# A change to a kernel

A Trainium2 kernel in Tile for eight cores. Each change is traced through the code before it is run; then its result is given, and at the end why.

## The inputs

From the reference program:

~~~python
D_MODEL = 1024
BATCH = 1
SEQ = 1024
DEPTH = 2
GRID_W = 64
CTX_LEN = 256
CONV_DIM = 1024
CONV_WIDTH = 3
MLSTM_HEADS = 4
MLSTM_HEAD_DIM = 256
MLSTM_DIM = MLSTM_HEADS * MLSTM_HEAD_DIM
MLSTM_CHUNK = 64
MLSTM_K_SCALE = MLSTM_HEAD_DIM ** -0.5
NEG_INIT = -1e30
MLA_HEADS = 16
QK_NOPE_DIM = 128
QK_ROPE_DIM = 64
V_HEAD_DIM = 128
Q_LORA_RANK = 384
KV_LORA_RANK = 256
MLA_DIM = MLA_HEADS * V_HEAD_DIM
MLA_SCALE = (QK_NOPE_DIM + QK_ROPE_DIM) ** -0.5
ROPE_BASE = 10000.0
Q_BLOCK = 128
EVEN_IN_SIZES = (CONV_DIM, CONV_DIM, CONV_DIM, CONV_DIM, MLSTM_DIM, MLSTM_DIM, MLSTM_DIM, MLSTM_DIM, MLSTM_DIM, 4 * MLSTM_HEADS)
EVEN_IN_DIM = 4 * CONV_DIM + 5 * MLSTM_DIM + 4 * MLSTM_HEADS
EVEN_MIX_DIM = CONV_DIM + MLSTM_DIM
ODD_IN_SIZES = (Q_LORA_RANK, KV_LORA_RANK, QK_ROPE_DIM, MLA_DIM)
ODD_IN_DIM = Q_LORA_RANK + KV_LORA_RANK + QK_ROPE_DIM + MLA_DIM
N_EVEN = (DEPTH + 1) // 2
N_ODD = DEPTH // 2
LN_EPS = 1e-5
RMS_EPS = 1e-6
_drawn_inputs = setup_float32
def setup_float32(seed: int = 0) -> dict:
    key = jax.random.key(0)
    ks = jax.random.split(key, 20)
    def nrm(k, shape, s):
        return jax.random.normal(k, shape, jnp.float32) * s
    i_bias = nrm(ks[10], (N_EVEN, 2, 1, MLSTM_HEADS), 0.1)
    f_bias = jnp.linspace(3.0, 6.0, MLSTM_HEADS, dtype=jnp.float32) + nrm(ks[11], (N_EVEN, 2, 1, MLSTM_HEADS), 0.1)
    return {
        'x': nrm(ks[0], (BATCH, SEQ, D_MODEL), 1.0),
        'c': nrm(ks[1], (BATCH, D_MODEL), 1.0),
        'ctx': nrm(ks[2], (BATCH, CTX_LEN, D_MODEL), 1.0),
        'c_ctx': nrm(ks[3], (D_MODEL,), 1.0),
        'mod_w': nrm(ks[4], (DEPTH, D_MODEL, 3 * D_MODEL), 0.5 * D_MODEL ** -0.5),
        'mod_b': nrm(ks[5], (DEPTH, 3 * D_MODEL), 0.01),
        'ln_g': 1.0 + nrm(ks[6], (DEPTH, D_MODEL), 0.01),
        'ln_b': nrm(ks[7], (DEPTH, D_MODEL), 0.01),
        'ev_w_in': nrm(ks[8], (N_EVEN, D_MODEL, EVEN_IN_DIM), D_MODEL ** -0.5),
        'ev_conv_w': nrm(ks[9], (N_EVEN, CONV_WIDTH, CONV_DIM), CONV_WIDTH ** -0.5),
        'ev_gate_b': jnp.concatenate([i_bias, f_bias], axis=2).reshape(N_EVEN, 4 * MLSTM_HEADS),
        'ev_w_out': nrm(ks[12], (N_EVEN, EVEN_MIX_DIM, D_MODEL), DEEPNORM_BETA * EVEN_MIX_DIM ** -0.5),
        'od_w_in': nrm(ks[13], (N_ODD, D_MODEL, ODD_IN_DIM), D_MODEL ** -0.5),
        'od_q_norm': 1.0 + nrm(ks[14], (N_ODD, Q_LORA_RANK), 0.01),
        'od_w_uq': nrm(ks[15], (N_ODD, Q_LORA_RANK, MLA_HEADS * (QK_NOPE_DIM + QK_ROPE_DIM)), Q_LORA_RANK ** -0.5),
        'od_kv_norm': 1.0 + nrm(ks[16], (N_ODD, KV_LORA_RANK), 0.01),
        'od_w_ukv': nrm(ks[17], (N_ODD, KV_LORA_RANK, MLA_HEADS * (QK_NOPE_DIM + V_HEAD_DIM)), KV_LORA_RANK ** -0.5),
        'od_w_out': nrm(ks[18], (N_ODD, MLA_DIM, D_MODEL), DEEPNORM_BETA * MLA_DIM ** -0.5),
    }
def setup_float32(seed=0):
    import zlib
    import numpy as np
    out = dict(_drawn_inputs(seed))
    spreads = {}
    factors = {'ln_g': 4.055,
     'ln_b': 4.193,
     'od_w_in': 2.99,
     'od_q_norm': 8.0,
     'od_w_uq': 8.0,
     'od_kv_norm': 8.0,
     'od_w_ukv': 2.959,
     'od_w_out': 3.004}
    for name, (base, spread) in spreads.items():
        noise = np.random.default_rng([zlib.crc32(name.encode()), seed]).standard_normal(out[name].shape)
        drawn = base * np.exp(spread * noise) if base else spread * noise
        out[name] = __import__('jax').numpy.asarray(drawn.astype(out[name].dtype))
    for name, factor in factors.items():
        out[name] = (out[name] * factor).astype(out[name].dtype)
    return out
def setup_inputs():
    return {k: jnp.asarray(v).astype(jnp.bfloat16) for k, v in setup_float32(0).items()}
~~~

## The kernel

This version passes the check below. Parts that the changes do not touch are left out, as marked.

~~~python
import math
import numpy as np
import concourse.bass as bass
from concourse import mybir
from concourse.kernels.custom_comms.mesh import (
    tile_mesh_allgather_device,
    tile_mesh_alltoall_device,
)
F32 = mybir.dt.float32
F32R = mybir.dt.float32r
F16 = mybir.dt.float16
BF = mybir.dt.bfloat16
AF = mybir.ActivationFunctionType
ALU = mybir.AluOpType
AX = mybir.AxisListType
GROUPS = [list(range(8))]
ALPHA = 4 ** 0.25
LN_EPS = 1e-5
RMS_EPS = 1e-6
MLA_SCALE = 192 ** -0.5
DBG = None
def input_shard_spec():
    a = ("core_a", "core_b", "hbm")
    return {
        "mod_w": (None, None, a),
        "mod_b": (None, a),
        "ev_conv_w": (None, None, a),
        "od_w_uq": (None, None, a),
        "od_w_ukv": (None, None, a),
    }
def dbg(name, ap):
    if DBG is not None:
        DBG(name, ap)
def const_tables():
    p = np.arange(128)
    ident = np.eye(128, dtype=np.float32)
    lower = (p[:, None] <= p[None, :]).astype(np.float32)
    upper = (p[:, None] >= p[None, :]).astype(np.float32)
    ones = np.ones((128, 128), np.float32)
    m0 = np.where(p[:, None] <= p[None, :], 0.0, 1e30).astype(np.float32)
    m1 = np.where(p[:, None] >= p[None, :], 0.0, 1e30).astype(np.float32)
    sel = np.zeros((128, 256), np.float32)
    sel[0, :128] = sel[2, :128] = 1.0
    sel[1, 128:] = sel[3, 128:] = 1.0
    return np.concatenate([ident, lower, upper, ones, m0, m1, sel], axis=1)
def bf16_bits(a):
    return (np.ascontiguousarray(a, np.float32).view(np.uint32) >> 16).astype(np.uint16)
def rope_tables():
    n = 1024
    t = np.arange(n)
    row = (t // 64).astype(np.float32)
    col = (t % 64).astype(np.float32)
    inv = (np.float32(10000.0) ** (-np.arange(16, dtype=np.float32) / np.float32(16))).astype(np.float32)
    ang = np.concatenate([row[:, None] * inv, col[:, None] * inv], axis=-1)
    return np.cos(ang).astype(np.float32), np.sin(ang).astype(np.float32)
def kernel(tc, ins, outs):
    nc = tc.nc
    V, S, G, T = nc.vector, nc.scalar, nc.gpsimd, nc.tensor
    SY = nc.sync
# ... lines 60 to 66 left out
    for pp in range(128):
# ... lines 68 to 70 left out
    q_tab = nc.inline_tensor(qtab * np.float32(MLA_SCALE), name="q_tab")
    def dma(out, in_, eng=None):
        return (eng or SY).dma_start(out=out, in_=in_)
    def ring(p):
        return tc.sbuf_pool(name=p, bufs=1, reuse_waits="tile")
    K_cm = tc.sbuf_pool(name="keep", bufs=1, side="left")
    K = K_cm.__enter__()
    srow = K.tile([64, 128], BF, name="srow")
    idf = K.tile([128, 128], F32, name="idf")
    ct = K.tile([128, 5 * 128 + 256], F32, name="ct")
    ident = idf[:]
    tri0, tri1 = ct[:, 0:128], ct[:, 128:256]
    ones = ct[:, 256:384]
    msk = [ct[:, 384:512], ct[:, 512:640]]
    sel = [ct[0:4, 640:768], ct[0:4, 768:896]]
    identb = K.tile([128, 128], BF, name="identb")
    ident16 = K.tile([128, 128], F16, name="ident16")
    onesb = K.tile([128, 128], BF, name="onesb")
    onesr = K.tile([128, 128], F32R, name="onesr")
    gb16 = K.tile([128, 16], BF, name="gb16")
    scol = K.tile([128, 46], F32, name="scol")
    srow2 = K.tile([64, 128], BF, name="srow2")
    mods = [K.tile([128, 8, 6], F32, name=f"mods{l}") for l in range(2)]
    sc1 = [K.tile([128, 8, 2], F32, name=f"sc1_{l}") for l in range(2)]
    xoA = K.tile([128, 8, 160], F32, name="xoA")
    mixr = [K.tile([128, 8, 160], F16, name=f"mixr{i}") for i in range(2)]
    wout = K.tile([128, 16, 1024], BF, name="wout")
    U_cm = tc.sbuf_pool(name="u", bufs=1, side="right")
    U = U_cm.__enter__()
    uhi = U.tile([128, 8, 1284], F16, name="uhi")
    wev = [U.tile([128, 8, 128], BF, name=f"wev{i}") for i in range(10)]
    wvg = U.tile([128, 8, 132], BF, name="wvg")
    wg16 = U.tile([128, 8, 16], BF, name="wg16")
    A_cm = tc.sbuf_pool(name="st1", bufs=1, side="left")
    A = A_cm.__enter__()
    q32 = A.tile([128, 1280], F32, name="q32")
    k32 = A.tile([128, 1280], F32, name="k32")
    q16 = A.tile([128, 2, 1280], F16, name="q16")
    k16 = A.tile([128, 2, 1280], F16, name="k16")
    v16 = A.tile([128, 10, 128], F16, name="v16")
    gts = A.tile([128, 2, 10, 2], F32, name="gts")
    mixc = A.tile([128, 8, 160], F16, name="mixc")
    mixm = A.tile([128, 8, 160], F16, name="mixm")
    gate = A.tile([128, 1280], F16, name="gate")
    bcol = A.tile([128, 10, 2], F32, name="bcol")
    btmp = A.tile([128, 10, 4], F32, name="btmp")
    hb = A.tile([128, 10, 2], F32, name="hb")
    PP_cm = tc.psum_pool(name="pp", bufs=1)
    PP = PP_cm.__enter__()
    def pw(dt=F32, n=512):
        return PP.tile([128, n], dt, name="w", bufs=3)
    def ps_(dt=F32, n=512):
        return PP.tile([128, n], dt, name="s", bufs=2)
    def sm(shape, dt=F32):
        return PP.tile(shape, dt, name="sm", bufs=1)
    B_cm = tc.sbuf_pool(name="st0", bufs=1, side="left")
    B = B_cm.__enter__()
    xT = B.tile([128, 8, 1280], BF, name="xT")
    modw = [B.tile([128, 8, 384], BF, name=f"modw{l}") for l in range(2)]
# ... lines 130 to 139 left out
    for n in range(5):
        t = B.tile([128, 2, 1024], BF, name="xn", bufs=4)
# ... lines 142 to 147 left out
    SECS = [(4, pid), (5, pid), (4, poth), (5, poth), (1, pid), (2, pid), (0, pid), (3, pid), (7, pid), (8, pid)]
    def load_wev(i):
        sec, off = SECS[i]
        dma(wev[i][:], wsrc[:, :, bass.ds(sec * 1024 + off * 128, 128)])
# ... lines 152 to 158 left out
    xo = B.tile([128, 2, 1024], BF, name="xn", bufs=4)
# ... lines 160 to 168 left out
    ulo = B.tile([128, 8, 1284], F16, name="ulo")
    head = pid_v // 2
    gb = A.tile([128, 4], F32, name="gb")
# ... lines 172 to 179 left out
    pst = sm([128, 64], BF)
    T.transpose(pst[:, 0:22], srow[0:22, :], identb[0:22, 0:22])
    V.tensor_copy(scol[:, 0:22], pst[:, 0:22])
    th = B.tile([128, 16], F32, name="th")
    S.activation(th[:], scol[:, 0:16], AF.Tanh, scale=0.5)
    sl = B.tile([128, 16], F32, name="sl")
    V.scalar_tensor_tensor(sl[:], th[:], 1.0, scol[:, 0:16], ALU.add, ALU.mult)
    V.tensor_single_scalar(sl[:], sl[:], 0.5, ALU.mult)
    crhs = B.tile([128, 8, 4], F16, name="crhs")
# ... lines 189 to 191 left out
    def mod_layer(l):
# ... lines 193 to 197 left out
        t = B.tile([128, 3, 4], F32, name=f"modt{l}")
        V.tensor_copy(t[:], ps[:])
        m = B.tile([128, 3, 2], F32, name=f"modm{l}")
# ... lines 201 to 219 left out
    CH = ((1, 0, 256), (0, 256, 768), (0, 768, 1280))
    V.tensor_copy(uhi[:, :, 0:2], mv0[:, 0:8, :])
    V.tensor_tensor(uhi[:, :, 2:4], mv0[:, 0:8, :], uhi[:, :, 0:2], ALU.subtract)
    for ci, (v, a, b) in enumerate(CH):
        for k in range(8):
            s_ = sc1[0][:, k, v : v + 1]
            if k % 4 == 3:
                S.activation(uhi[:, k, 4 + a : 4 + b], xT[:, k, a:b], AF.Copy, scale=s_)
            else:
                V.tensor_single_scalar(uhi[:, k, 4 + a : 4 + b], xT[:, k, a:b], s_, ALU.mult)
    def lows(ci):
        v, a, b = CH[ci]
        for k in range(8):
            s_ = sc1[0][:, k, v : v + 1]
            V.scalar_tensor_tensor(
                ulo[:, k, 4 + a : 4 + b], xT[:, k, a:b], s_, uhi[:, k, 4 + a : 4 + b], ALU.mult, ALU.subtract
            )
    def wide(i, precise, evac):
        for ci, (v, a, b) in enumerate(CH):
            ps = pw()
            c0, c1 = (0, 260) if ci == 0 else (a + 4, b + 4)
            for k in range(8):
                T.matmul(
                    ps[:, 0 : c1 - c0], wev[i][:, k], uhi[:, k, c0:c1], start=(k == 0), stop=(k == 7), skip_group_check=True,
                )
            o = 4 if ci == 0 else 0
            if precise:
                for k in range(8):
                    T.matmul(
                        ps[:, o : o + b - a], wev[i][:, k], ulo[:, k, a + 4 : b + 4], start=False, stop=(k == 7),
                        skip_group_check=True,
                    )
            if ci == 0:
                V.tensor_copy(btmp[:, i, :], ps[:, 0:4])
                V.tensor_tensor(bcol[:, i, :], btmp[:, i, 0:2], btmp[:, i, 2:4], ALU.add)
            evac(v, a, b, ps[:, o : o + b - a], bcol[:, i, v : v + 1])
# ... lines 256 to 261 left out
    bias_v = A.tile([128, 2, 132], F32, name="bias_v")
# ... lines 263 to 265 left out
    brow = A.tile([4, 132], F32, name="brow")
# ... lines 267 to 274 left out
    for n in range(10):
# ... lines 276 to 278 left out
        for k in range(8):
            T.matmul(pv[:], uhi[:, k, ts], wvg[:, k, :], start=(k == 0), stop=(k == 7))
        for k in range(8):
            T.matmul(
                pv[:, 128:132], ulo[:, k, ts], wvg[:, k, 128:132], start=False, stop=(k == 7), skip_group_check=True
            )
        V.tensor_tensor(v16[:, n, :], pv[:, 0:128], bias_v[:, v, 0:128], ALU.add)
        for d in range(2):
            V.tensor_tensor(
                gts[:, d, seqpos[d][n], :], pv[:, 128 + d : 132 : 2], bias_v[:, v, 128 + d : 132 : 2], ALU.add
            )
    f_ = gts[:, :, :, 1]
    i_ = gts[:, :, :, 0]
    ab = A.tile([128, 2, 10], F32, name="ab")
    V.scalar_tensor_tensor(ab[:], f_, -1.0, f_, ALU.mult, ALU.max)
    S.activation(ab[:], ab[:], AF.Exp, scale=-1.0)
    S.activation(ab[:], ab[:], AF.Ln, bias=1.0)
    lf = A.tile([128, 2, 10], F32, name="lf")
    V.scalar_tensor_tensor(lf[:], f_, 0.0, ab[:], ALU.min, ALU.subtract)
    pf = sm([128, 2, 2, 10])
    T.matmul(pf[:, 0, 0, :], tri0, lf[:, 0, :], start=True, stop=True)
    T.matmul(pf[:, 0, 1, :], tri1, lf[:, 1, :], start=True, stop=True)
    T.matmul(pf[:, 1, :, :], ones, lf[:, :, :], start=True, stop=True)
    tot = A.tile([128, 2, 10], F32, name="tot")
    V.tensor_copy(tot[:], pf[:, 1])
    Fc = A.tile([128, 2, 10], F32, name="Fc")
# ... lines 305 to 308 left out
    ac = A.tile([128, 2, 10], F32, name="ac")
    V.tensor_tensor(ac[:], i_, Fc[:], ALU.subtract)
    def split(src, n, nm):
        parts = []
        cur = src
        for p_ in range(n):
            h = A.tile([128, 2, 10], BF, name=f"{nm}{p_}")
            V.tensor_copy(h[:], cur[:])
            parts.append(h)
            if p_ < n - 1:
                nx = A.tile([128, 2, 10], F32, name=f"{nm}r{p_}")
                V.tensor_tensor(nx[:], cur[:], h[:], ALU.subtract)
                cur = nx
        return parts
    ap = split(ac, 3, "as")
    def ev_q(v, a, b, p, bc):
        V.tensor_scalar(q32[:, a:b], p, bc, 0.0625, ALU.add, ALU.mult)
        S.copy(q16[:, 0, a:b], q32[:, a:b])
    def ev_k(v, a, b, p, bc):
        S.activation(k32[:, a:b], p, AF.Identity, bias=bc)
        V.tensor_copy(k16[:, 0, a:b], k32[:, a:b])
# ... lines 330 to 340 left out
    for k in range(8):
        po = sm([128, 160], BF)
        T.transpose(po[:, 0:32], xo[0:32, 0, k * 128 : k * 128 + 128], identb[0:32, 0:32])
        T.transpose(po[:, 32:160], xo[:, 1, k * 128 : k * 128 + 128], identb[:])
        S.activation(xoA[:, k], po[:], AF.Copy, scale=ALPHA)
    B_cm.__exit__(None, None, None)
    M_cm = tc.sbuf_pool(name="ml", bufs=1, side="left", reuse_waits="tile")
    M = M_cm.__enter__()
    neg = M.tile([128, 1], F32, name="neg")
    V.memset(neg[:], -1e30)
    Gb = [M.tile([128, 1280], F32, name=f"Gb{d}") for d in range(2)]
    gcol = M.tile([128, 2, 10], F32, name="gcol")
    Wd = [[None] * 10 for _ in range(2)]
    PIECES = (
        [[(0, 512)], [(512, 1024)], [(1024, 1280)]],
        [[(0, 256), (1024, 1280)], [(512, 1024)], [(256, 512)]],
    )
    den_in = M.tile([128, 2, 10], F32, name="den_in")
    for d in range(2):
        g = Gb[d]
        As = M.tile([128, 1280], F32, name="As")
        Dc = M.tile([128, 1280], F32, name="Dc")
        nn = As
        qh = M.tile([128, 1280], BF, name="qh")
        ql = M.tile([128, 1280], BF, name="ql")
        init = neg[:]
        ninit = 0.0
        for group in PIECES[d]:
            pa = ps_()
            c = 0
            for a, b in group:
                for t in range(a // 128, b // 128):
                    for p_ in range(3):
                        T.matmul(
                            pa[:, c + t * 128 - a : c + t * 128 - a + 128],
                            ap[p_][:, d, seqpos[d][t] : seqpos[d][t] + 1].to_broadcast([128, 128]),
                            identb[:], start=(p_ == 0), stop=(p_ == 2), skip_group_check=True,
                        )
# ... lines 379 to 396 left out
                else:
# ... lines 398 to 400 left out
                    elif b == 1280:
                        G.tensor_tensor(Dc[:, a : b - 1], g[:, a + 1 : b], g[:, a : b - 1], ALU.subtract)
                        G.tensor_tensor(Dc[:, b - 1 : b], g[:, 0:1], g[:, b - 1 : b], ALU.subtract)
                    else:
                        G.tensor_tensor(Dc[:, a:b], g[:, a + 1 : b + 1], g[:, a:b], ALU.subtract)
                S.activation(Dc[:, a:b], Dc[:, a:b], AF.Exp)
                G.tensor_tensor(As[:, a:b], As[:, a:b], k32[:, a:b], ALU.mult)
                if d == 0:
                    V.tensor_tensor_scan(nn[:, a:b], Dc[:, a:b], As[:, a:b], ninit, ALU.mult, ALU.add)
                    ninit = nn[:, b - 1 : b]
                else:
                    V.tensor_tensor_scan(nn[:, rv], Dc[:, rv], As[:, rv], ninit, ALU.mult, ALU.add)
                    ninit = nn[:, a : a + 1]
                qn = M.tile([128, 512], F32, name="qn", bufs=2)
                n_ = b - a
                G.tensor_tensor(qn[:, 0:n_], nn[:, a:b], q32[:, a:b], ALU.mult)
                S.copy(qh[:, a:b], qn[:, 0:n_])
                G.tensor_tensor(ql[:, a:b], qn[:, 0:n_], qh[:, a:b], ALU.subtract)
        pd = sm([128, 10])
        for t in range(10):
            for p_, x in enumerate((qh, ql)):
                T.matmul(
                    pd[:, t : t + 1], x[:, t * 128 : t * 128 + 128], onesb[:, 0:1], start=(p_ == 0), stop=(p_ == 1),
                    skip_group_check=True,
                )
        V.tensor_copy(den_in[:, d], pd[:])
        for j in range(10):
            ab_ = ac[:, d, seqpos[d][j] : seqpos[d][j] + 1]
            if d == 0:
                lo, hi = j * 128, 1280
                rng = [((j + 1) * 128, 1280)] if j < 9 else []
            elif j >= 2:
                lo, hi = 256, j * 128 + 128
                rng = [(256, j * 128)] if j > 2 else []
            else:
                lo, hi = 0, 1280
                rng = [(256, 1280)] + ([(0, 128)] if j == 1 else [])
            w = M.tile([128, hi - lo], F16, name=f"W{d}_{j}")
            Wd[d][j] = (w, lo)
            for x0, x1 in rng:
                S.activation(w[:, x0 - lo : x1 - lo], g[:, x0:x1], AF.Exp, bias=ab_, scale=-1.0)
            dt_ = M.tile([128, 128], F32, name="dtmp", bufs=2)
            V.scalar_tensor_tensor(dt_[:], g[:, j * 128 : j * 128 + 128], ab_, msk[d], ALU.subtract, ALU.add)
            S.activation(w[:, j * 128 - lo : j * 128 + 128 - lo], dt_[:], AF.Exp, scale=-1.0)
    dall = M.tile([128, 8, 20], F32, name="dall")
    tile_mesh_allgather_device(
        tc, dall[:], den_in[:].rearrange("p d b -> p (d b)"), "R p f -> S p R f", replica_groups=GROUPS
    )
    for d in range(2):
        for t in range(10):
            gj = M.tile([128, 128], F32, name="dtmp", bufs=2)
            V.scalar_tensor_tensor(
                gj[:], Gb[d][:, t * 128 : t * 128 + 128], 1.0, ident, ALU.mult, ALU.mult, accum_out=gcol[:, d, t : t + 1]
            )
    em = M.tile([128, 2, 10], F32, name="em")
    V.tensor_tensor(em[:, 0], Fc[:, 0], gcol[:, 0], ALU.add)
    V.tensor_tensor(em[:, 1, 0:2], Fc[:, 1, 1::-1], gcol[:, 1, 0:2], ALU.add)
    V.tensor_tensor(em[:, 1, 2:10], Fc[:, 1, 9:1:-1], gcol[:, 1, 2:10], ALU.add)
    S.activation(em[:], em[:], AF.Exp, scale=-1.0)
    dbg("Gb0", Gb[0][:])
    dbg("Gb1", Gb[1][:])
    dsum = M.tile([128, 2, 10], F32, name="dsum")
    dv = dsum[:].rearrange("p d b -> p (d b)")
    dpair = M.tile([128, 2, 20], F32, name="dpair")
    V.tensor_copy(dpair[:], dall[:, bass.ds(head * 2, 2), :])
    V.tensor_tensor(dv, dpair[:, 0, :], dpair[:, 1, :], ALU.add)
    V.scalar_tensor_tensor(dsum[:], dsum[:], -1.0, dsum[:], ALU.mult, ALU.max)
    V.tensor_tensor(dsum[:], dsum[:], em[:], ALU.max)
    V.reciprocal(dsum[:], dsum[:])
    V.tensor_single_scalar(dsum[:], dsum[:], 0.25, ALU.mult)
    dbg("rec", dsum[:])
    rp = split(dsum, 2, "rs")
    hs = []
    for t0, t1 in ((0, 256), (256, 768), (768, 1280)):
        ph = [PP.tile([128, 512], F32, name=f"ph{d}", bufs=1) for d in range(2)]
        js = list(range(2)) if t0 == 0 else list(range(10))
        use = {}
        for d in range(2):
# ... lines 479 to 491 left out
        for j in js:
# ... lines 493 to 501 left out
            for d in range(2):
                if not us[d]:
                    continue
                x0, x1 = us[d]
                w, lo = Wd[d][j]
                Pt = M.tile([128, 512], F16, name="Pt", bufs=3)
                V.tensor_tensor(Pt[:, 0 : x1 - x0], pS[:, x0 - t0 : x1 - t0], w[:, x0 - lo : x1 - lo], ALU.mult)
                last = j == max(use[d])
                T.matmul(
                    ph[d][:, x0 - t0 : x1 - t0], v16[:, j, :], Pt[:, 0 : x1 - x0],
                    start=first[d], stop=last, skip_group_check=True,
                )
                first[d] = False
        n = t1 - t0
        hh = M.tile([128, 512], F16, name=f"hh{t0}")
        h1 = M.tile([128, 512], F16, name="h1")
        for d in range(2):
            pr = sm([128, 512])
            for t in range(t0 // 128, t1 // 128):
                for p_ in range(2):
                    T.matmul(
                        pr[:, t * 128 - t0 : t * 128 - t0 + 128], rp[p_][:, d, t : t + 1].to_broadcast([128, 128]),
                        identb[:], start=(p_ == 0), stop=(p_ == 1), skip_group_check=True,
                    )
            rb = M.tile([128, 512], F32, name="rb", bufs=2)
            S.copy(rb[:, 0:n], pr[:, 0:n])
            V.tensor_tensor((hh, h1)[d][:, 0:n], ph[d][:, 0:n], rb[:, 0:n], ALU.mult)
        V.tensor_tensor(hh[:, 0:n], hh[:, 0:n], h1[:, 0:n], ALU.add)
        hs.append(hh)
    pst = sm([128, 64], BF)
    T.transpose(pst[:, 0:24], srow2[0:24, :], identb[0:24, 0:24])
    V.tensor_copy(scol[:, 22:46], pst[:, 0:24])
    lng0, lnb0, cwc, qnc, kvnc = scol[:, 22:30], scol[:, 30:38], scol[:, 38:41], scol[:, 41:44], scol[:, 44:46]
    cw5 = A.tile([128, 3], F32, name="cw5")
    V.tensor_single_scalar(cw5[:], cwc, 0.5, ALU.mult)
    c16 = A.tile([128, 1280], F16, name="c16")
    pp = A.tile([128, 1283], F16, name="pp")
    G.memset(pp[:], 0.0)
    wide(4, False, lambda v, a, b, p, bc: S.activation(c16[:, a:b], p, AF.Identity, bias=bc))
    def ev_x(v, a, b, p, bc):
        o = 1 if v else 2
        V.scalar_tensor_tensor(pp[:, a + o : b + o], p, bc, c16[:, a:b], ALU.add, ALU.mult)
    wide(5, False, ev_x)
    cvo = A.tile([128, 1281], F16, name="cvo")
    V.tensor_single_scalar(cvo[:], pp[:, 1:1282], cw5[:, 1:2], ALU.mult)
    V.scalar_tensor_tensor(cvo[:], pp[:, 0:1281], cw5[:, 0:1], cvo[:], ALU.mult, ALU.add)
    V.scalar_tensor_tensor(cvo[:], pp[:, 2:1283], cw5[:, 2:3], cvo[:], ALU.mult, ALU.add)
    bc16 = A.tile([128, 1280], F16, name="c16")
    def ev_b(v, a, b, p, bc):
        o = 0 if v else 1
        V.scalar_tensor_tensor(bc16[:, a:b], p, bc, cvo[:, a + o : b + o], ALU.add, ALU.mult)
    wide(6, False, ev_b)
    def th_half(i, out):
        def f(v, a, b, p, bc):
            V.tensor_single_scalar(hb[:, i, v : v + 1], bc, 0.5, ALU.mult)
            S.activation(out[:, a:b], p, AF.Tanh, bias=hb[:, i, v : v + 1], scale=0.5)
        return f
    def silu2(i, tz, zz):
        f = th_half(i, tz)
        def g_(v, a, b, p, bc):
            f(v, a, b, p, bc)
            S.activation(zz[:, a:b], p, AF.Identity, bias=bc)
            V.scalar_tensor_tensor(zz[:, a:b], tz[:, a:b], 1.0, zz[:, a:b], ALU.add, ALU.mult)
        return g_
    tz = A.tile([128, 1280], F16, name="tz")
    zz = A.tile([128, 1280], F16, name="zz")
    wide(7, False, silu2(7, tz, zz))
    for a, b, o_ in ((0, 256, mixc[:, :, 0:32]), (256, 1280, mixc[:, :, 32:160])):
        V.tensor_tensor(
            o_, zz[:, a:b].rearrange("p (s f) -> p s f", s=8), bc16[:, a:b].rearrange("p (s f) -> p s f", s=8), ALU.mult
        )
    dbg("mixc", mixc[:])
    tile_mesh_alltoall_device(tc, mixr[0][:], mixc[:], replica_groups=GROUPS)
    to = A.tile([128, 1280], F16, name="cvo")
    wide(8, False, th_half(8, to))
    tz2 = A.tile([128, 1280], F16, name="tz")
    zz2 = A.tile([128, 1280], F16, name="zz")
# ... lines 579 to 581 left out
    for ti, (t0, t1) in enumerate(((0, 256), (256, 768), (768, 1280))):
# ... lines 583 to 598 left out
    R2_cm = tc.sbuf_pool(name="r2", bufs=1, side="right", reuse_waits="tile")
    R2 = R2_cm.__enter__()
    L_cm = tc.sbuf_pool(name="l1", bufs=1, side="left", reuse_waits="tile")
    L = L_cm.__enter__()
    PW_cm = tc.psum_pool(name="pl1", bufs=1, reuse_waits="tile")
    PW = PW_cm.__enter__()
    def pa_(dt=F32, n=512):
        return PW.tile([128, n], dt, name="a", bufs=3)
    def pb_(dt=F32, n=512):
        return PW.tile([128, n], dt, name="b", bufs=5)
    wod = R2.tile([128, 8, 2752], BF, name="wod")
    for i in range(4):
        dma(wod[:, 2 * i : 2 * i + 2], ins["od_w_in"][0, 256 * i : 256 * i + 256, :].rearrange("(k p) c -> p k c", p=128))
    krt = L.tile([128, 2, 128], F32, name="krt")
    dma(krt[:], kr_tab[:, :, bass.ds(pid * 128, 128)].rearrange("a p t -> p a t"))
    wuq = L.tile([128, 3, 384], BF, name="wuq")
    dma(wuq[:], ins["od_w_uq"][0, :, :].rearrange("(k p) c -> p k c", p=128))
    wukv = L.tile([128, 2, 512], BF, name="wukv")
    dma(wukv[:], ins["od_w_ukv"][0, :, :].rearrange("(k p) c -> p k c", p=128))
    qt = L.tile([128, 2, 1024], F32, name="qt")
    dma(qt[:], q_tab[:, :, :].rearrange("a p t -> p a t"))
    lnbc = L.tile([128, 4, 1024], BF, name="lnbc")
    for i, (nm, l) in enumerate((("ln_g", 0), ("ln_b", 0), ("ln_g", 1), ("ln_b", 1))):
        dma(lnbc[:, i], ins[nm][l : l + 1, :].to_broadcast([128, 1024]))
    wkr = L.tile([128, 2, 8, 128], BF, name="wkr")
    for o in (0, 64):
        G.tensor_copy(wkr[:, 0, :, o : o + 64], wod[:, :, 640:704])
        G.tensor_single_scalar(wkr[:, 1, :, o : o + 32], wod[:, :, 672:704], -1.0, ALU.mult)
        G.tensor_copy(wkr[:, 1, :, o + 32 : o + 64], wod[:, :, 640:672])
    wrope = L.tile([128, 3, 128], BF, name="wrope")
    wswap = L.tile([128, 3, 128], BF, name="wswap")
    for h in range(2):
# ... lines 631 to 634 left out
    cA = L.tile([128, 8, 2], F32, name="cA")
    cB = L.tile([128, 8, 2], F32, name="cB")
# ... lines 637 to 640 left out
    MG = ((0, 3), (3, 6), (6, 8))
    py = [pa_() for _ in MG]
    for half in range(2):
        for gi, (m0, m1) in enumerate(MG):
            for m in range(m0, m1):
                for kk in range(8):
                    T.matmul(
                        py[gi][:, (m - m0) * 160 : (m - m0) * 160 + 160],
                        wout[:, half * 8 + kk, m * 128 : m * 128 + 128], mixr[half][:, kk, :],
                        start=(half == 0 and kk == 0 and m == m0), stop=(kk == 7), skip_group_check=True,
                    )
    r = L.tile([128, 8, 160], F32, name="r")
    rb16 = L.tile([128, 8, 160], F32R, name="u32")
    sq = L.tile([128, 8, 160], F32R, name="sq")
    pst = pb_()
    for gi, (m0, m1) in enumerate(MG):
        for m in range(m0, m1):
            o = (m - m0) * 160
# ... lines 659 to 669 left out
    mean = L.tile([128, 160], F32, name="mean")
    V.tensor_single_scalar(mean[:], pst[:, 0:160], 1.0 / 1024, ALU.mult)
    msq = L.tile([128, 160], F32, name="msq")
    V.tensor_tensor(msq[:], mean[:], mean[:], ALU.mult)
    rstd = L.tile([128, 160], F32, name="rstd")
# ... lines 675 to 678 left out
    u32 = L.tile([128, 8, 160], F32, name="u32")
    u1h = L.tile([128, 8, 160], F16, name="u1h")
    u1l = L.tile([128, 8, 160], F16, name="u1l")
    for m0 in range(0, 8, 2):
        ms = slice(m0, m0 + 2)
        V.tensor_tensor(r[:, ms], r[:, ms], mean[:].unsqueeze(1).to_broadcast([128, 2, 160]), ALU.subtract)
        V.tensor_tensor(r[:, ms], r[:, ms], rstd[:].unsqueeze(1).to_broadcast([128, 2, 160]), ALU.mult)
        for m in (m0, m0 + 1):
            for v, a, b in ((1, 0, 32), (0, 32, 160)):
                S.activation(u32[:, m, a:b], r[:, m, a:b], AF.Identity, bias=cB[:, m, v : v + 1], scale=cA[:, m, v : v + 1])
        S.copy(u1h[:, ms], u32[:, ms])
        V.tensor_tensor(u1l[:, ms], u32[:, ms], u1h[:, ms], ALU.subtract)
    dbg("n0", r[:])
    plq, plk, pls = pb_(), pb_(), pb_()
    jobs = [(plq, j * 128, wod[:, :, j * 128 : j * 128 + 128], 32) for j in range(3)]
    jobs += [(plk, j * 160, wod[:, :, 384 + j * 128 : 512 + j * 128], 0) for j in range(2)]
    jobs += [(plk, 320, wkr[:, 0], 0), (pls, 0, wkr[:, 1], 32)]
    for part, uu in enumerate((u1h, u1l)):
        for k in range(8):
            seen = set()
            for ps, o, w, t0 in jobs:
                T.matmul(
                    ps[:, o : o + 160 - t0], w[:, k], uu[:, k, t0:160],
                    start=(part == 0 and k == 0 and id(ps) not in seen), stop=(part == 1 and k == 7),
                    skip_group_check=True,
                )
                seen.add(id(ps))
    sqq = L.tile([128, 384], F32R, name="sqq")
    sqk = L.tile([128, 320], F32R, name="sqk")
# ... lines 708 to 714 left out
    rms = L.tile([128, 288], F32, name="rms")
# ... lines 716 to 719 left out
    snd = L.tile([128, 864], F16, name="snd")
    rt = L.tile([128, 2, 128], F32, name="rt")
# ... lines 722 to 735 left out
    rcv = L.tile([128, 8, 864], F16, name="rcv")
    tile_mesh_allgather_device(tc, rcv[:], snd[:], "R p f -> S p R f", replica_groups=GROUPS)
    dbg("snd", snd[:])
    zt = L.tile([128, 512], F16, name="zt", bufs=2)
    zs = L.tile([128, 2048], F16, name="sq")
    for n in range(4):
        cs = slice(n * 512, n * 512 + 512)
        zt = L.tile([128, 512], F16, name="zt", bufs=2)
        pz = pa_()
        for k in range(8):
            T.matmul(pz[:], u1h[:, k, 32:160], wod[:, k, 704 + n * 512 : 1216 + n * 512], start=(k == 0), stop=(k == 7))
        S.activation(zt[:], pz[:], AF.Tanh, scale=0.5)
        V.tensor_single_scalar(zs[:, cs], pz[:], 0.5, ALU.mult)
        V.scalar_tensor_tensor(zs[:, cs], zt[:], 1.0, zs[:, cs], ALU.add, ALU.mult)
    hA = L.tile([128, 1024], F32, name="u32")
    gbc = L.tile([128, 1024], F32, name="gbc")
    for m in range(8):
        cs = slice(m * 128, m * 128 + 128)
        p_ = pb_()
        T.transpose(p_[:, 0:128], r[:, m, 32:160], ident)
        T.matmul(
            p_[:, 128:256], mv1[:, 16 + m, 0:1].to_broadcast([128, 128]), ident, start=True, stop=True, skip_group_check=True
# ... lines 758 to 762 left out
    wod2 = K.tile([128, 16, 1024], BF, name="wout")
    for i in range(4):
        dma(wod2[:, 4 * i : 4 * i + 4], ins["od_w_out"][0, 512 * i : 512 * i + 512, :].rearrange("(k p) c -> p k c", p=128))
    qn = L.tile([128, 2, 1024], F32R, name="qn")
    qr = L.tile([128, 1024], F32R, name="qr")
    kn = L.tile([128, 2, 1280], F32R, name="kn")
    kr = L.tile([128, 1280], F32R, name="kr")
    v1 = L.tile([128, 10, 256], F16, name="v1")
    S.copy(kr[:, 0:1024].rearrange("p (r f) -> p r f", r=8), rcv[:, :, 736:864])
    S.copy(kr[:, 1024:1280].rearrange("p (r f) -> p r f", r=8), rcv[:, :, 704:736])
    kvc = L.tile([128, 2, 256], F16, name="kvc")
    for k in range(2):
        G.tensor_copy(kvc[:, k].rearrange("p (r f) -> p r f", r=8), rcv[:, :, 384 + k * 160 : 416 + k * 160])
    ev = [0]
    def evac(out, in_, scale=None):
        ev[0] += 1
        if ev[0] % 2:
            if scale is None:
                V.tensor_copy(out, in_)
            else:
                V.tensor_single_scalar(out, in_, scale, ALU.mult)
        else:
            S.activation(out, in_, AF.Copy, scale=1.0 if scale is None else scale)
    def make_q(c):
# ... lines 787 to 801 left out
        t1_ = L.tile([128, 512], F32, name="t1_")
        t2_ = L.tile([128, 512], F32, name="t2_")
# ... lines 804 to 806 left out
    def make_k(h):
        for c in range(3):
            pp_ = pb_()
            n = 512 if c < 2 else 256
            for k in range(2):
                b0 = 384 + k * 160
                rhs = rcv[:, 4 * c : 4 * c + 4, b0 + 32 : b0 + 160] if c < 2 else rcv[:, :, b0 : b0 + 32]
                T.matmul(pp_[:, 0:n], wukv[:, k, 256 * h : 256 * h + 128], rhs, start=(k == 0), stop=(k == 1))
            evac(kn[:, h, c * 512 : c * 512 + n], pp_[:, 0:n])
# ... lines 816 to 829 left out
    PA = PA_cm.__enter__()
    CHK = ((0, 512), (512, 1024), (1024, 1280))
    gzT = L.tile([128, 16, 128], F16, name="qt")
    zv = zs[:].rearrange("p (r h f) -> p r h f", r=8, h=2)
    big = L.tile([128, 4, 1280], F16, name="rcv")
    def scores(h, R):
        ts_ = slice(R * 128, R * 128 + 128)
        hp = slice(64 * h, 64 * h + 64)
        ps = PA.tile([128, 1536], F32, name="S", bufs=2)
        for s0, s1 in CHK:
            T.matmul(ps[:, s0:s1], qn[:, h, ts_], kn[:, h, s0:s1], start=True, stop=False)
            T.matmul(ps[:, s0:s1], qr[hp, ts_], kr[hp, s0:s1], start=False, stop=True)
        return ps
    def attend(h, R, ps, osnd):
        Pn = big[:, R % 2]
        mx = L.tile([128, 2], F32, name="mx", bufs=2)
        dn = L.tile([128, 2], F32, name="dn", bufs=2)
# ... lines 847 to 850 left out
        PT = big[:, 2 + R % 2].rearrange("p (a b) -> p a b", a=10)
        for half in range(2):
            pt = PA.tile([128, 640], F16, name="pt", bufs=2)
# ... lines 854 to 861 left out
        po = PA.tile([128, 512], F32, name="pt", bufs=2)
# ... lines 863 to 865 left out
    def gather(h, osnd):
        orv = L.tile([128, 8, 128], F16, name=("t1_", "t2_")[h])
        tile_mesh_alltoall_device(tc, orv[:], osnd[:], replica_groups=GROUPS)
        gz = orv
        V.tensor_tensor(gz[:], orv[:], zv[:, :, h, :], ALU.mult)
        for i in range(2):
            p_ = PA.tile([128, 640], F16, name="pt", bufs=2)
            for j in range(4):
                T.transpose(p_[:, j * 128 : j * 128 + 128], gz[:, 4 * i + j, :], ident16[:])
            V.tensor_copy(gzT[:, 8 * h + 4 * i : 8 * h + 4 * i + 4].rearrange("p a b -> p (a b)"), p_[:, 0:512])
    seq = [(h, R) for h in range(2) for R in range(8)]
    osnd = [L.tile([128, 8, 128], F16, name=("u1h", "wkr")[h]) for h in range(2)]
    nxt = scores(*seq[0])
    for i, (h, R) in enumerate(seq):
# ... lines 880 to 886 left out
    py2 = [PA.tile([128, 1536], F32, name="S", bufs=2) for _ in range(1)][0]
# ... lines 888 to 894 left out
    r1 = L.tile([128, 1024], F32, name="r")
    st6 = L.tile([128, 2, 6], F32, name="st6")
# ... lines 897 to 905 left out
    mvv = L.tile([128, 2], F32, name="mvv")
    V.bn_aggr(mvv[:], st6[:])
    rs = L.tile([128, 1], F32, name="rs")
    V.tensor_single_scalar(rs[:], mvv[:, 1:2], LN_EPS, ALU.add)
    S.activation(rs[:], rs[:], AF.Ln)
    S.activation(rs[:], rs[:], AF.Exp, scale=-0.5)
    ob = L.tile([128, 1024], BF, name="u1l")
    ov = outs[0][0, :, :].rearrange("(r p) d -> p r d", p=128)
    oall_ = R2.tile([128, 2, 8, 512], BF, name="wod")
    oall = [oall_[:, n] for n in range(2)]
    for n in range(2):
        cs = slice(n * 512, n * 512 + 512)
        V.tensor_scalar(r1[:, cs], r1[:, cs], mvv[:, 0:1], rs[:], ALU.subtract, ALU.mult)
        V.tensor_tensor(r1[:, cs], r1[:, cs], lnbc[:, 2, cs], ALU.mult)
        V.tensor_tensor(ob[:, cs], r1[:, cs], lnbc[:, 3, cs], ALU.add)
        tile_mesh_allgather_device(tc, oall[n], ob[:, cs], "R p f -> S p R f", replica_groups=GROUPS)
        dma(ov[:, 0:4, cs], oall[n][:, 0:4])
        dma(ov[:, 4:8, cs], oall[n][:, 4:8], nc.scalar)
# ... lines 924 to 928 left out
~~~

## The check

Each version is built for the chip and then run in the instruction-level simulator with its race detector on. The run must end, and the outputs must be finite and agree with the reference within bounds. A version can fail by a data race, a semaphore race, a deadlock, NaN or inf, wrong values, a read of memory that it has not written, or a refusal by the build. The simulator fills memory that was never written with NaN and refuses most reads of bytes that still belong to an earlier tile. Tile gives a tile its slot at its first write; tiles of one tag take their slots in the order in which the code first writes them, while other ready work may be reordered; a deadlock over slots is found when the kernel is built.

## Change 1, to the kernel above

~~~diff
--- before.py
+++ after.py
@@ -231,6 +231,11 @@
         v, a, b = CH[ci]
         for k in range(8):
             s_ = sc1[0][:, k, v : v + 1]
+            if k in (2, 5):
+                tmp = B.tile([128, 512], F32, name="lotmp", bufs=1)
+                S.activation(tmp[:, 0 : b - a], xT[:, k, a:b], AF.Copy, scale=s_)
+                G.tensor_tensor(ulo[:, k, 4 + a : 4 + b], tmp[:, 0 : b - a], uhi[:, k, 4 + a : 4 + b], ALU.subtract)
+                continue
             V.scalar_tensor_tensor(
                 ulo[:, k, 4 + a : 4 + b], xT[:, k, a:b], s_, uhi[:, k, 4 + a : 4 + b], ALU.mult, ALU.subtract
             )
@@ -287,6 +292,9 @@
             V.tensor_tensor(
                 gts[:, d, seqpos[d][n], :], pv[:, 128 + d : 132 : 2], bias_v[:, v, 128 + d : 132 : 2], ALU.add
             )
+    pst = sm([128, 64], BF)
+    T.transpose(pst[:, 0:24], srow2[0:24, :], identb[0:24, 0:24])
+    V.tensor_copy(scol[:, 22:46], pst[:, 0:24])
     f_ = gts[:, :, :, 1]
     i_ = gts[:, :, :, 0]
     ab = A.tile([128, 2, 10], F32, name="ab")
@@ -347,6 +355,7 @@
     M_cm = tc.sbuf_pool(name="ml", bufs=1, side="left", reuse_waits="tile")
     M = M_cm.__enter__()
     neg = M.tile([128, 1], F32, name="neg")
+    zreg = G.to_reg(0.0)
     V.memset(neg[:], -1e30)
     Gb = [M.tile([128, 1280], F32, name=f"Gb{d}") for d in range(2)]
     gcol = M.tile([128, 2, 10], F32, name="gcol")
@@ -356,13 +365,14 @@
         [[(0, 256), (1024, 1280)], [(512, 1024)], [(256, 512)]],
     )
     den_in = M.tile([128, 2, 10], F32, name="den_in")
+    dq = []
     for d in range(2):
         g = Gb[d]
         As = M.tile([128, 1280], F32, name="As")
         Dc = M.tile([128, 1280], F32, name="Dc")
         nn = As
-        qh = M.tile([128, 1280], BF, name="qh")
-        ql = M.tile([128, 1280], BF, name="ql")
+        qh = M.tile([128, 1280], BF, name=f"qh{d}")
+        ql = M.tile([128, 1280], BF, name=f"ql{d}")
         init = neg[:]
         ninit = 0.0
         for group in PIECES[d]:
@@ -411,65 +421,68 @@
                 else:
                     V.tensor_tensor_scan(nn[:, rv], Dc[:, rv], As[:, rv], ninit, ALU.mult, ALU.add)
                     ninit = nn[:, a : a + 1]
-                qn = M.tile([128, 512], F32, name="qn", bufs=2)
+                qn = M.tile([128, 512], F32, name="qn", bufs=1)
                 n_ = b - a
                 G.tensor_tensor(qn[:, 0:n_], nn[:, a:b], q32[:, a:b], ALU.mult)
                 S.copy(qh[:, a:b], qn[:, 0:n_])
                 G.tensor_tensor(ql[:, a:b], qn[:, 0:n_], qh[:, a:b], ALU.subtract)
-        pd = sm([128, 10])
-        for t in range(10):
-            for p_, x in enumerate((qh, ql)):
-                T.matmul(
-                    pd[:, t : t + 1], x[:, t * 128 : t * 128 + 128], onesb[:, 0:1], start=(p_ == 0), stop=(p_ == 1),
-                    skip_group_check=True,
-                )
-        V.tensor_copy(den_in[:, d], pd[:])
+        dq.append((qh, ql))
         for j in range(10):
             ab_ = ac[:, d, seqpos[d][j] : seqpos[d][j] + 1]
             if d == 0:
                 lo, hi = j * 128, 1280
-                rng = [((j + 1) * 128, 1280)] if j < 9 else []
+                rng = [(lo, hi)]
             elif j >= 2:
                 lo, hi = 256, j * 128 + 128
-                rng = [(256, j * 128)] if j > 2 else []
+                rng = [(lo, hi)]
             else:
                 lo, hi = 0, 1280
-                rng = [(256, 1280)] + ([(0, 128)] if j == 1 else [])
+                rng = [(0, 1280)] if j == 1 else [(0, 128), (256, 1280)]
             w = M.tile([128, hi - lo], F16, name=f"W{d}_{j}")
             Wd[d][j] = (w, lo)
             for x0, x1 in rng:
                 S.activation(w[:, x0 - lo : x1 - lo], g[:, x0:x1], AF.Exp, bias=ab_, scale=-1.0)
-            dt_ = M.tile([128, 128], F32, name="dtmp", bufs=2)
-            V.scalar_tensor_tensor(dt_[:], g[:, j * 128 : j * 128 + 128], ab_, msk[d], ALU.subtract, ALU.add)
-            S.activation(w[:, j * 128 - lo : j * 128 + 128 - lo], dt_[:], AF.Exp, scale=-1.0)
-    dall = M.tile([128, 8, 20], F32, name="dall")
-    tile_mesh_allgather_device(
-        tc, dall[:], den_in[:].rearrange("p d b -> p (d b)"), "R p f -> S p R f", replica_groups=GROUPS
-    )
-    for d in range(2):
-        for t in range(10):
-            gj = M.tile([128, 128], F32, name="dtmp", bufs=2)
-            V.scalar_tensor_tensor(
-                gj[:], Gb[d][:, t * 128 : t * 128 + 128], 1.0, ident, ALU.mult, ALU.mult, accum_out=gcol[:, d, t : t + 1]
-            )
-    em = M.tile([128, 2, 10], F32, name="em")
-    V.tensor_tensor(em[:, 0], Fc[:, 0], gcol[:, 0], ALU.add)
-    V.tensor_tensor(em[:, 1, 0:2], Fc[:, 1, 1::-1], gcol[:, 1, 0:2], ALU.add)
-    V.tensor_tensor(em[:, 1, 2:10], Fc[:, 1, 9:1:-1], gcol[:, 1, 2:10], ALU.add)
-    S.activation(em[:], em[:], AF.Exp, scale=-1.0)
-    dbg("Gb0", Gb[0][:])
-    dbg("Gb1", Gb[1][:])
-    dsum = M.tile([128, 2, 10], F32, name="dsum")
-    dv = dsum[:].rearrange("p d b -> p (d b)")
-    dpair = M.tile([128, 2, 20], F32, name="dpair")
-    V.tensor_copy(dpair[:], dall[:, bass.ds(head * 2, 2), :])
-    V.tensor_tensor(dv, dpair[:, 0, :], dpair[:, 1, :], ALU.add)
-    V.scalar_tensor_tensor(dsum[:], dsum[:], -1.0, dsum[:], ALU.mult, ALU.max)
-    V.tensor_tensor(dsum[:], dsum[:], em[:], ALU.max)
-    V.reciprocal(dsum[:], dsum[:])
-    V.tensor_single_scalar(dsum[:], dsum[:], 0.25, ALU.mult)
-    dbg("rec", dsum[:])
-    rp = split(dsum, 2, "rs")
+            dg = w[:, j * 128 - lo : j * 128 + 128 - lo]
+            sg = 1 if d == 0 else -1
+            G.affine_select(dg, dg, [[sg, 128]], ALU.is_ge, zreg, base=0, channel_multiplier=-sg)
+    def denominators():
+        pd = sm([128, 2, 10])
+        for d in range(2):
+            for t in range(10):
+                for p_, x in enumerate(dq[d]):
+                    T.matmul(
+                        pd[:, d, t : t + 1], x[:, t * 128 : t * 128 + 128], onesb[:, 0:1],
+                        start=(p_ == 0), stop=(p_ == 1), skip_group_check=True,
+                    )
+        V.tensor_copy(den_in[:], pd[:])
+        dall = M.tile([128, 8, 20], F32, name="dall")
+        tile_mesh_allgather_device(
+            tc, dall[:], den_in[:].rearrange("p d b -> p (d b)"), "R p f -> S p R f", replica_groups=GROUPS
+        )
+        for d in range(2):
+            for t in range(10):
+                gj = M.tile([128, 128], F32, name="dtmp")
+                V.scalar_tensor_tensor(
+                    gj[:], Gb[d][:, t * 128 : t * 128 + 128], 1.0, ident, ALU.mult, ALU.mult, accum_out=gcol[:, d, t : t + 1]
+                )
+        em = M.tile([128, 2, 10], F32, name="em")
+        V.tensor_tensor(em[:, 0], Fc[:, 0], gcol[:, 0], ALU.add)
+        V.tensor_tensor(em[:, 1, 0:2], Fc[:, 1, 1::-1], gcol[:, 1, 0:2], ALU.add)
+        V.tensor_tensor(em[:, 1, 2:10], Fc[:, 1, 9:1:-1], gcol[:, 1, 2:10], ALU.add)
+        S.activation(em[:], em[:], AF.Exp, scale=-1.0)
+        dbg("Gb0", Gb[0][:])
+        dbg("Gb1", Gb[1][:])
+        dsum = M.tile([128, 2, 10], F32, name="dsum")
+        dv = dsum[:].rearrange("p d b -> p (d b)")
+        dpair = M.tile([128, 2, 20], F32, name="dpair")
+        V.tensor_copy(dpair[:], dall[:, bass.ds(head * 2, 2), :])
+        V.tensor_tensor(dv, dpair[:, 0, :], dpair[:, 1, :], ALU.add)
+        V.scalar_tensor_tensor(dsum[:], dsum[:], -1.0, dsum[:], ALU.mult, ALU.max)
+        V.tensor_tensor(dsum[:], dsum[:], em[:], ALU.max)
+        V.reciprocal(dsum[:], dsum[:])
+        V.tensor_single_scalar(dsum[:], dsum[:], 0.25, ALU.mult)
+        dbg("rec", dsum[:])
+        return split(dsum, 2, "rs")
     hs = []
     for t0, t1 in ((0, 256), (256, 768), (768, 1280)):
         ph = [PP.tile([128, 512], F32, name=f"ph{d}", bufs=1) for d in range(2)]
@@ -512,6 +525,8 @@
                     start=first[d], stop=last, skip_group_check=True,
                 )
                 first[d] = False
+        if t0 == 0:
+            rp = denominators()
         n = t1 - t0
         hh = M.tile([128, 512], F16, name=f"hh{t0}")
         h1 = M.tile([128, 512], F16, name="h1")
@@ -523,14 +538,11 @@
                         pr[:, t * 128 - t0 : t * 128 - t0 + 128], rp[p_][:, d, t : t + 1].to_broadcast([128, 128]),
                         identb[:], start=(p_ == 0), stop=(p_ == 1), skip_group_check=True,
                     )
-            rb = M.tile([128, 512], F32, name="rb", bufs=2)
+            rb = M.tile([128, 512], F32, name="rb", bufs=1)
             S.copy(rb[:, 0:n], pr[:, 0:n])
             V.tensor_tensor((hh, h1)[d][:, 0:n], ph[d][:, 0:n], rb[:, 0:n], ALU.mult)
         V.tensor_tensor(hh[:, 0:n], hh[:, 0:n], h1[:, 0:n], ALU.add)
         hs.append(hh)
-    pst = sm([128, 64], BF)
-    T.transpose(pst[:, 0:24], srow2[0:24, :], identb[0:24, 0:24])
-    V.tensor_copy(scol[:, 22:46], pst[:, 0:24])
     lng0, lnb0, cwc, qnc, kvnc = scol[:, 22:30], scol[:, 30:38], scol[:, 38:41], scol[:, 41:44], scol[:, 44:46]
     cw5 = A.tile([128, 3], F32, name="cw5")
     V.tensor_single_scalar(cw5[:], cwc, 0.5, ALU.mult)
@@ -544,8 +556,10 @@
     wide(5, False, ev_x)
     cvo = A.tile([128, 1281], F16, name="cvo")
     V.tensor_single_scalar(cvo[:], pp[:, 1:1282], cw5[:, 1:2], ALU.mult)
-    V.scalar_tensor_tensor(cvo[:], pp[:, 0:1281], cw5[:, 0:1], cvo[:], ALU.mult, ALU.add)
-    V.scalar_tensor_tensor(cvo[:], pp[:, 2:1283], cw5[:, 2:3], cvo[:], ALU.mult, ALU.add)
+    for tap, nm in ((0, "tz"), (2, "zz")):
+        tp_ = A.tile([128, 1281], F16, name=nm)
+        V.tensor_single_scalar(tp_[:], pp[:, tap : tap + 1281], cw5[:, tap : tap + 1], ALU.mult)
+        V.tensor_tensor(cvo[:], cvo[:], tp_[:], ALU.add)
     bc16 = A.tile([128, 1280], F16, name="c16")
     def ev_b(v, a, b, p, bc):
         o = 0 if v else 1
@@ -563,8 +577,8 @@
             S.activation(zz[:, a:b], p, AF.Identity, bias=bc)
             V.scalar_tensor_tensor(zz[:, a:b], tz[:, a:b], 1.0, zz[:, a:b], ALU.add, ALU.mult)
         return g_
-    tz = A.tile([128, 1280], F16, name="tz")
-    zz = A.tile([128, 1280], F16, name="zz")
+    tz = A.tile([128, 1281], F16, name="tz")
+    zz = A.tile([128, 1281], F16, name="zz")
     wide(7, False, silu2(7, tz, zz))
     for a, b, o_ in ((0, 256, mixc[:, :, 0:32]), (256, 1280, mixc[:, :, 32:160])):
         V.tensor_tensor(
@@ -606,25 +620,21 @@
         return PW.tile([128, n], dt, name="a", bufs=3)
     def pb_(dt=F32, n=512):
         return PW.tile([128, n], dt, name="b", bufs=5)
-    wod = R2.tile([128, 8, 2752], BF, name="wod")
-    for i in range(4):
-        dma(wod[:, 2 * i : 2 * i + 2], ins["od_w_in"][0, 256 * i : 256 * i + 256, :].rearrange("(k p) c -> p k c", p=128))
+    wodsrc = ins["od_w_in"][0, :, :].rearrange("(k p) c -> p k c", p=128)
+    wodA = R2.tile([128, 8, 704], BF, name="woda")
+    dma(wodA[:], wodsrc[:, :, 0:704])
+    wodZ = R2.tile([128, 8, 2048], BF, name="wodz")
     krt = L.tile([128, 2, 128], F32, name="krt")
     dma(krt[:], kr_tab[:, :, bass.ds(pid * 128, 128)].rearrange("a p t -> p a t"))
     wuq = L.tile([128, 3, 384], BF, name="wuq")
     dma(wuq[:], ins["od_w_uq"][0, :, :].rearrange("(k p) c -> p k c", p=128))
     wukv = L.tile([128, 2, 512], BF, name="wukv")
     dma(wukv[:], ins["od_w_ukv"][0, :, :].rearrange("(k p) c -> p k c", p=128))
-    qt = L.tile([128, 2, 1024], F32, name="qt")
-    dma(qt[:], q_tab[:, :, :].rearrange("a p t -> p a t"))
-    lnbc = L.tile([128, 4, 1024], BF, name="lnbc")
-    for i, (nm, l) in enumerate((("ln_g", 0), ("ln_b", 0), ("ln_g", 1), ("ln_b", 1))):
-        dma(lnbc[:, i], ins[nm][l : l + 1, :].to_broadcast([128, 1024]))
     wkr = L.tile([128, 2, 8, 128], BF, name="wkr")
     for o in (0, 64):
-        G.tensor_copy(wkr[:, 0, :, o : o + 64], wod[:, :, 640:704])
-        G.tensor_single_scalar(wkr[:, 1, :, o : o + 32], wod[:, :, 672:704], -1.0, ALU.mult)
-        G.tensor_copy(wkr[:, 1, :, o + 32 : o + 64], wod[:, :, 640:672])
+        G.tensor_copy(wkr[:, 0, :, o : o + 64], wodA[:, :, 640:704])
+        G.tensor_single_scalar(wkr[:, 1, :, o : o + 32], wodA[:, :, 672:704], -1.0, ALU.mult)
+        G.tensor_copy(wkr[:, 1, :, o + 32 : o + 64], wodA[:, :, 640:672])
     wrope = L.tile([128, 3, 128], BF, name="wrope")
     wswap = L.tile([128, 3, 128], BF, name="wswap")
     for h in range(2):
@@ -649,6 +659,14 @@
                         wout[:, half * 8 + kk, m * 128 : m * 128 + 128], mixr[half][:, kk, :],
                         start=(half == 0 and kk == 0 and m == m0), stop=(kk == 7), skip_group_check=True,
                     )
+    G.tensor_copy(wodZ[0:1, 0, 0:1], mixr[1][0:1, 0, 0:1])
+    for i in range(4):
+        dma(wodZ[:, 2 * i : 2 * i + 2], wodsrc[:, 2 * i : 2 * i + 2, 704:2752])
+    qt = L.tile([128, 2, 1024], F32, name="qt")
+    dma(qt[:], q_tab[:, :, :].rearrange("a p t -> p a t"))
+    lnbc = L.tile([128, 4, 1024], BF, name="lnbc")
+    for i, (nm, l) in enumerate((("ln_g", 0), ("ln_b", 0), ("ln_g", 1), ("ln_b", 1))):
+        dma(lnbc[:, i], ins[nm][l : l + 1, :].to_broadcast([128, 1024]))
     r = L.tile([128, 8, 160], F32, name="r")
     rb16 = L.tile([128, 8, 160], F32R, name="u32")
     sq = L.tile([128, 8, 160], F32R, name="sq")
@@ -690,8 +708,8 @@
         V.tensor_tensor(u1l[:, ms], u32[:, ms], u1h[:, ms], ALU.subtract)
     dbg("n0", r[:])
     plq, plk, pls = pb_(), pb_(), pb_()
-    jobs = [(plq, j * 128, wod[:, :, j * 128 : j * 128 + 128], 32) for j in range(3)]
-    jobs += [(plk, j * 160, wod[:, :, 384 + j * 128 : 512 + j * 128], 0) for j in range(2)]
+    jobs = [(plq, j * 128, wodA[:, :, j * 128 : j * 128 + 128], 32) for j in range(3)]
+    jobs += [(plk, j * 160, wodA[:, :, 384 + j * 128 : 512 + j * 128], 0) for j in range(2)]
     jobs += [(plk, 320, wkr[:, 0], 0), (pls, 0, wkr[:, 1], 32)]
     for part, uu in enumerate((u1h, u1l)):
         for k in range(8):
@@ -743,7 +761,7 @@
         zt = L.tile([128, 512], F16, name="zt", bufs=2)
         pz = pa_()
         for k in range(8):
-            T.matmul(pz[:], u1h[:, k, 32:160], wod[:, k, 704 + n * 512 : 1216 + n * 512], start=(k == 0), stop=(k == 7))
+            T.matmul(pz[:], u1h[:, k, 32:160], wodZ[:, k, n * 512 : n * 512 + 512], start=(k == 0), stop=(k == 7))
         S.activation(zt[:], pz[:], AF.Tanh, scale=0.5)
         V.tensor_single_scalar(zs[:, cs], pz[:], 0.5, ALU.mult)
         V.scalar_tensor_tensor(zs[:, cs], zt[:], 1.0, zs[:, cs], ALU.add, ALU.mult)
@@ -911,7 +929,7 @@
     S.activation(rs[:], rs[:], AF.Exp, scale=-0.5)
     ob = L.tile([128, 1024], BF, name="u1l")
     ov = outs[0][0, :, :].rearrange("(r p) d -> p r d", p=128)
-    oall_ = R2.tile([128, 2, 8, 512], BF, name="wod")
+    oall_ = R2.tile([128, 2, 8, 512], BF, name="wodz")
     oall = [oall_[:, n] for n in range(2)]
     for n in range(2):
         cs = slice(n * 512, n * 512 + 512)
~~~

### Trace

1. Hunks in order.
 - `lows`: for k 2 and 5, ScalarE writes `lotmp` (B, one slot) and GpSimd writes `ulo`.
 - The `srow2` transpose moves to before the gate maths (tag `sm`).
 - `zreg` register added.
 - `qh0/1`, `ql0/1` per direction; `qn` 2→1 slots; `pd` and the gather move into `denominators()`.
 - `W` tiles: one Exp over the whole range, then `G.affine_select` on the diagonal. `dtmp` and `rb` drop to one slot.
 - `denominators()` is called inside the first t0 trip.
 - Conv: two taps go through tags `tz`, `zz`, now 1281 wide.
 - `wod` splits into `wodA`, `wodZ`; the `qt`, `lnbc` loads move; `oall_` takes tag `wodz`.

2. `lows`. For ci 0, b-a = 256; for ci 1 and 2, 512: all fit `tmp` [128,512]. The old value was x*s - uhi; the new one rounds x*s into F32, then subtracts, and both steps are fp32. Six tiles share one slot: write by `S.activation`, read by `G.tensor_tensor`, next write waits for that read. GpSimd operands `tmp`, `uhi`, `ulo` are all SBUF. `ulo` columns 4+a..4+b are still all written for every k. Closed.

3. `srow2`. The new reader stands after the gate projections, and `pst` precedes `pf` in the one-slot tag `sm`; the copy to `scol[:, 22:46]` frees it. `scol[:, 0:22]` is disjoint. The load of `srow2` is not printed; Tile orders the read behind it if it precedes the new place in the code, which the printed lines do not show.

4. Space, left stack with right-side U, in bytes padded to 32.
 - K: `wout` 32768, `xoA` 5120, `mixr` 5120, `ct` 3584, small tiles 3040: 49632.
 - A: q32/k32/q16/k16 20480, v16/mixc/mixm/gate 10240, c16 2560, pp, cvo, tz, zz 4*2592 = 10368, small tiles about 3260: about 46910.
 - U: 20544 + 20480 + 2112 + 256 = 43392.
 - B printed: xT 20480, modw 12288, xn 16384, ulo 20544, lotmp 2048, small 384: 72128.
 - M printed: W 28416, Gb 10240, As+Dc 10240, qh/ql 10240, qn 2048, dtmp 512, dall 640, rb 2048, hh 3072, h1 1024, Pt 3072, small 576: 72128.
 The sum is about 212060 against about 212,800, leaving about 750 bytes for unprinted tiles. The M growth is 5120 - 2048 - 512 - 2048 = 512. Tight; the printed lines do not show an overflow.

5. `qn` with one slot. GpSimd writes it, `S.copy` reads it, then GpSimd reads it for `ql`; the next piece writes after both. No reader depends on a later write. `qh{d}` and `ql{d}` must live until `denominators()`; their separate names keep d=1 from needing d=0's slot. With the old name, d=1 would have waited for matmuls placed after it. Closed by `name=f"qh{d}"`.

6. Diagonal masks. For d=0, `sg`=1: value x - p >= 0 keeps p <= x, which is `m0`. For d=1: p - x >= 0, which is `m1`. Coverage for d=0: j=0 writes 0..1280, j=5 writes 640..1280, j=9 writes 1152..1280. For d=1: j=9 writes 256..1280, j=2 writes 256..384, j=1 writes 0..1280, j=0 writes 0..128 and 256..1280. Each is the old range plus the diagonal. `dg` is F16 in SBUF, legal memory for GpSimd, and each core rewrites its own partitions. Readers of `w` follow through Tile's dependencies.

7. Can the unmasked Exp overflow? The old code added 1e30 before Exp, so dead cells became exp(-huge) = 0. Now cells before position j hold exp(a_j - g_x), which may exceed 1. Head 0's forget bias is near 3, so with f of spread about 1 the mean log-forget is about -0.075 and one block drifts about 9 to 10. With input-gate spread the exponent can be around 9 to 12; F16 ends at 65504, exponent 11.09. An inf in some dead cell is possible, not certain. `affine_select` then puts `zreg` in those cells: a selection, not a product, so inf does not become inf*0. The live cells have g_x >= a_j and stay <= 1. What reaches `Pt` is finite. The risk left is a check on intermediate values.

8. `denominators()`. `pd` [128,2,10] is 80 bytes in one bank; each column's pair is start then stop before the next column's start. The Trainium skill's PSUM page says `first_mm` clears bits, not data, so finished columns survive. `den_in` is written whole, then gathered. `gcol` is filled by 20 accumulating instructions through one-slot `dtmp`, all on VectorE. `rp` is first read at `rp[p_]` in the same t0=0 trip, after the call. The `ph` banks of that trip wait for `rp`; nothing in `denominators()` needs a `ph` slot, only `sm`, whose last holder before it, `po`, is read into `xoA` first. No cycle. All cores issue the gather in the same order.

9. `rb` with one slot: ScalarE writes, VectorE reads, next d waits. `pr` likewise. Closed.

10. Conv. `pp` has 1283 columns; tap 2 reads 2..1283, in bounds. `tp_` under `tz` is read by the add into `cvo` before the later `tz` tile's first write by Tanh; same for `zz`. Values: an extra F16 rounding per tap, about 5e-4 relative, small. Later slices stop at 1280, within 1281.

11. `wod`. 704 + 2048 = 2752 columns: 11264 + 32768 = 44032 bytes, the old size. `wodZ` column n*512 corresponds to source 704+n*512, matching the old operand. Keys use `wodA` 384..640 and rope 640..704, in bounds. The `G.tensor_copy` into one element of `wodZ` waits for `mixr[1]`; DMA 0 then overwrites that element, a write-after-write that Tile orders. The four DMAs cover k 0..7. `oall_` needs 16384 bytes in the 32768 slot and waits for the gate matmuls.

12. `qt` and `lnbc` are loaded after the `wodZ` DMAs on SY, so they can wait for `mixr[1]`; the printed work producing `mixr[1]` precedes them and does not need them. Their printed readers (the final `lnbc[:, 2, cs]`) come later; `make_q` is partly left out, but is called after.

13. Forecast: no certain fault follows from the lines. The riskiest new access is the F16 Exp over dead diagonal cells, possibly inf, closed for the values by `G.affine_select(dg, dg, ...)` before any product. Second is the roughly 750-byte space margin, then the unprinted load of `srow2`. The version is expected to pass, with an intermediate inf as the leading way to fail.

Verdict before the run: it passes the check (chance of passing: 62 in 100).

### Result

The version produced NaN or inf.

~~~text
concourse.bass_interp.WorkerFailure: Worker process crashed during simulation: 1 (exit code 1), 2 (exit code 1)
Worker 1 raised bass_rust.NonfiniteError: W0_1_1012 has 8 nonfinite elements, 0.048828125%
(The other workers' errors are in this exception's `raised`, and on stderr.)
~~~

## Trying a fix

Step 7 found it. `W0_1_1012` is the `W` tile of d=0, j=1, on worker 1; its 8 elements at 0.048828125% make 16384 cells, the 128 by 128 `dg`. The F16 overflow is already there when the select reads it; masking must precede Exp.

~~~diff
--- before.py
+++ after.py
@@ -356,5 +356,5 @@
     M = M_cm.__enter__()
     neg = M.tile([128, 1], F32, name="neg")
-    zreg = G.to_reg(0.0)
+    freg = G.to_reg(1e30)
     V.memset(neg[:], -1e30)
     Gb = [M.tile([128, 1280], F32, name=f"Gb{d}") for d in range(2)]
@@ -432,11 +432,11 @@
             if d == 0:
                 lo, hi = j * 128, 1280
-                rng = [(lo, hi)]
+                rng = [((j + 1) * 128, 1280)] if j < 9 else []
             elif j >= 2:
                 lo, hi = 256, j * 128 + 128
-                rng = [(lo, hi)]
+                rng = [(256, j * 128)] if j > 2 else []
             else:
                 lo, hi = 0, 1280
-                rng = [(0, 1280)] if j == 1 else [(0, 128), (256, 1280)]
+                rng = [(256, 1280)] + ([(0, 128)] if j == 1 else [])
             w = M.tile([128, hi - lo], F16, name=f"W{d}_{j}")
             Wd[d][j] = (w, lo)
@@ -445,5 +445,9 @@
             dg = w[:, j * 128 - lo : j * 128 + 128 - lo]
             sg = 1 if d == 0 else -1
-            G.affine_select(dg, dg, [[sg, 128]], ALU.is_ge, zreg, base=0, channel_multiplier=-sg)
+            dt_ = M.tile([128, 128], F32, name="dtmp")
+            G.affine_select(
+                dt_[:], g[:, j * 128 : j * 128 + 128], [[sg, 128]], ALU.is_ge, freg, base=0, channel_multiplier=-sg
+            )
+            S.activation(dg, dt_[:], AF.Exp, bias=ab_, scale=-1.0)
     def denominators():
         pd = sm([128, 2, 10])
~~~

Dead cells now enter Exp as about -1e30 and leave as 0; live exponents stay at or below 0, so no F16 overflow remains in either direction. GpSimd still does the masking. `dtmp` already has its 512 bytes and is written and read in order, so space is unchanged. The risks are the 1e30 fill register and a later fault that this one hid, such as slot order around `denominators()`. Chance of passing: 80 in 100.

The patched version passed the check.

The pass confirms that masking ahead of `AF.Exp` removes the nonfinite cells, and that `G.affine_select` takes the fill 1e30; the patched version was not run on a chip. The patch cures the fault, since no dead cell overflows. It gives up the single Exp over the whole range, and the one-slot `dtmp` makes each block's select wait for the previous block's Exp. The restored `rng` lines were not tested alone.

## Why change 1 failed

The deciding rule comes from the check and the message: a nonfinite value that a later instruction such as this select reads fails, even one that it is about to replace. Before the change `msk[d]` protected these lines, because it added 1e30 to the dead cells ahead of `AF.Exp`, which then gave 0.

On a chip only the checker objects, because `affine_select` selects `zreg` over those cells before any product reads them (not run).

The trace in hindsight. Step 7 reached the mechanism and then set it aside: "An inf in some dead cell is possible, not certain", with "The risk left is a check on intermediate values". Step 13 forecast a pass although step 7's own range, 9 to 12, straddles its limit of 11.09. Step 7 assumed a typical drift for head 0 and added the input-gate spread, but did not take the extreme over 20 diagonal blocks on each of eight cores. The printed `f_bias` from 3.0, the removed `msk[d]` term and F16 `w` were enough to forecast the overflow as the failure, and the check lists NaN or inf as a failure of its own beside wrong values.

The selection argument itself stands, but it shows only that the products stay finite. The W total of 28416 bytes recounts correctly. The tight space margin and the earlier `srow2` read remain in the patched version, which passed, so neither was a fault in the check.

To carry over. When a mask added before an Exp is replaced by a select after it, bound the exponent in the dead cells against the output dtype, over every block and core, since this check rejects an intermediate inf even when the select would discard it.
